# A change to a kernel

A Trainium2 kernel in raw Bass. Each change is traced through the code before it is run; then its result is given, and at the end why.

## The inputs

From the reference program:

~~~python
D_MODEL = 1024
BATCH = 1
SEQ = 512
DEPTH = 1
CHUNK = 64
Q_BLOCK = 128
A_HEADS = 8
A_HEAD_DIM = 64
A_WIDTH = A_HEADS * A_HEAD_DIM
B_HEADS = 8
B_Q_RANK = 256
B_KV_RANK = 128
B_NOPE = 64
B_ROPE = 32
B_V_DIM = 64
B_WIDTH = B_HEADS * B_V_DIM
ROPE_BASE = 10000.0
FFN_HIDDEN = 2816
NORM_EPS = 1e-6
NEG_INF = -1e30
IN_SIZES = (A_WIDTH, A_WIDTH, A_WIDTH, A_HEADS, B_Q_RANK, B_KV_RANK, B_ROPE, D_MODEL, D_MODEL)
IN_WIDTH = 3 * A_WIDTH + A_HEADS + B_Q_RANK + B_KV_RANK + B_ROPE + 2 * D_MODEL
NSA_HEADS = 16
NSA_KV_GROUPS = 2
NSA_HEADS_PER_GROUP = NSA_HEADS // NSA_KV_GROUPS
NSA_HEAD_DIM = 64
CMP_BLOCK = 32
CMP_STRIDE = 16
CMP_HIDDEN = 256
SLC_BLOCK = 64
SLC_TOPN = 16
WINDOW = 512
ROPE_THETA = 500000.0
ROPE_DIM = NSA_HEAD_DIM // 4
FORCED_SCORE = 1.0e4
RET_HEADS = 8
RET_KEY_DIM = 64
RET_VAL_DIM = 128
RET_CHUNK = 128
RET_ROPE_THETA = 10000.0
D_FF = 2816
EPS = 1e-6
GN_EPS = 1e-5
NEG_INF_2 = -1e30
NSA_Q_W = NSA_HEADS * NSA_HEAD_DIM
D_IN = sum(IN_WIDTHS)
def setup_inputs(seed=0):
    out = dict(first_inputs(seed))
    for name, value in second_inputs(seed + 1).items():
        if name != "x":
            out[name + "_2"] = value
    return out
def setup_inputs(seed=0):
    import zlib
    import numpy as np
    out = dict(_drawn_inputs(seed))
    spreads = {}
    factors = {'q_a_norm_g': 8.0,
     'kv_a_norm_g': 6.924,
     'b_gate': 8.0,
     'ffn1_norm_2': 5.867,
     'mix_norm_2': 4.389,
     'cmp_pos_emb_2': 52.201,
     'ret_gn_gain_2': 23.613,
     'ffn2_norm_2': 20.52,
     'final_norm_2': 22.416}
    for name, (base, spread) in spreads.items():
        noise = np.random.default_rng([zlib.crc32(name.encode()), seed]).standard_normal(out[name].shape)
        drawn = base * np.exp(spread * noise) if base else spread * noise
        out[name] = __import__('jax').numpy.asarray(drawn.astype(out[name].dtype))
    for name, factor in factors.items():
        out[name] = (out[name] * factor).astype(out[name].dtype)
    return out
~~~

## The kernel

This version passes the check below. Parts that the changes do not touch are left out, as marked.

~~~python
from contextlib import ExitStack
import numpy as np
import concourse.bass as bass
from concourse import mybir
P = 128
D = 1024
S = 512
KT = D // P
TB = S // P
FF = 2816
FT = FF // P
RING = 4
# ... lines 13 to 52 left out
def build_program(nc, stream, xt, cols, tables, rows, decays, pos, w2, out):
    top = ExitStack()
    with top:
# ... lines 56 to 133 left out
        def mm3(to, a_hi, a_lo, b_hi, b_lo, start=True, stop=True):
# ... lines 135 to 137 left out
        def mm2(to, both, first, second, start=True, stop=True):
            nc.tensor.matmul(to, both, first, start=start, stop=False, skip_group_check=True)
            return nc.tensor.matmul(to, both, second, start=False, stop=stop, skip_group_check=True)
        def tile_chunk(slot, to, b_hi, b_lo, at=0, tiles=KT, normed=None):
# ... lines 142 to 180 left out
        def joint_gains(dve):
# ... lines 182 to 186 left out
            nc.vector.tensor_scalar(weights, weights, EPS, None, ALU.add).then_inc(gains_made, 1)
# ... lines 188 to 191 left out
        ffn_sems = {k: sem(f"ffn_{k}") for k in ("scaled", "silu", "product", "hi", "lo", "x", "done")}
# ... lines 193 to 216 left out
        def feed_forward(name, factor, gain, source_done, banks_free, joint=None, closing=None, opened=None):
# ... lines 218 to 273 left out
            def pe_part(pe):
# ... lines 275 to 347 left out
                def down(j, k, start, stop, i=0, n=0):
                    pe.wait_ge(s["lo"], k + (b + 3))
                    slot = ready(pe, first_down, j, i, n)
                    for o in (range(KT) if stop else DOWN_ORDER):
# ... lines 352 to 358 left out
                        if stop and o < KT - 1:
                            last.then_inc(s["done"], 1)
# ... lines 361 to 377 left out
                for o in range(KT):
# ... lines 379 to 384 left out
                    if o < KT - 1:
                        end.then_inc(s["done"], 1)
# ... lines 387 to 544 left out
            def dve_part(dve):
# ... lines 546 to 552 left out
                for k in range(1, KT):
# ... lines 554 to 556 left out
                    nc.vector.tensor_tensor(total_sq, squares[:, 0, :] if k == 1 else total_sq, squares[:, k % 4, :],
                                            ALU.add).then_inc(m["added"], 1)
# ... lines 559 to 577 left out
                def joined(to, bank, n):
                    nc.vector.tensor_tensor(to, banks[bank][:, 0:H], snaps[:, n], ALU.add).then_inc(c["gated"], 1)
                def seven(i, q, more):
# ... lines 581 to 606 left out
                    if joint and q == 1 and more:
                        dve.wait_ge(f["square"], i + 1)
                        dve.wait_ge(f["added"], i + 1)
                        nc.vector.tensor_tensor(fin_r[:], banks[3][:], fin_r[:], ALU.add).then_inc(f["added"], 1)
# ... lines 611 to 650 left out
                for k in range(KT):
                    if k < KT - 1:
                        dve.wait_ge(s["done"], done_before + k + 1)
                    else:
                        finished(dve, first_down, FT - 1)
                    nc.vector.scalar_tensor_tensor(x[:, k, :], banks[k][:], factor, x[:, k, :],
                                                   ALU.mult, ALU.add).then_inc(s["x"], 1)
# ... lines 658 to 681 left out
            def squares_to(dve, k):
# ... lines 683 to 685 left out
                nc.vector.tensor_tensor(total_sq, squares[:, 0, :] if k == 1 else total_sq, squares[:, k % 4, :],
                                        ALU.add).then_inc(m["added"], 1)
            def pool_part(pool):
# ... lines 689 to 691 left out
                def sums(i, q):
                    pool.wait_ge(raw_in[q], 32 * i + (raw_loaded + 32))
                    a11, a12, a21, a22 = (raw_of(n, i, q) for n in (S2, S4, S3, S1))
                    nc.gpsimd.tensor_tensor(a22, a21, a22, ALU.add).then_inc(c["sum"], 1)
# ... lines 696 to 837 left out
        def attention(q_raw, k_raw, v_raw, y_tile, scale, latent, fg):
# ... lines 839 to 951 left out
            def joined(dve, h):
# ... lines 953 to 955 left out
                nc.vector.tensor_tensor(y1[r, to, :], y1[r, to, :], banks[6 + h % 2][r, :], ALU.add).then_inc(s["out"], 1)
# ... lines 957 to 981 left out
            def biased(dve, h):
                for place_of, qb in enumerate(SCORE_ORDER):
# ... lines 984 to 990 left out
                    nc.vector.tensor_tensor_reduce(prob[:, h % 2, scores_rows(qb)], score_bank(qb), bias, 1.0, -3.0e38,
                                                   ALU.add, ALU.max, top_s[:, n:n + 1]).then_inc(s["biased"], 1)
# ... lines 993 to 1040 left out
        def mixer1():
# ... lines 1042 to 1167 left out
            def act_part(act):
# ... lines 1169 to 1252 left out
                def between_b(act, h):
                    for k in ({4: (0, 1), 5: (2, 3), 6: (4, 5), 7: (6,)}.get(h, ())):
# ... lines 1255 to 1261 left out
            def dve_part(dve):
# ... lines 1263 to 1282 left out
                for j in range(8):
# ... lines 1284 to 1292 left out
                    if j == 3:
                        step(nc.vector.tensor_scalar(rope_c[r, :], rope_s[r, :], 1.0 / TWO_PI[3], MAGIC, ALU.mult, ALU.add))
                        step(nc.vector.tensor_scalar(rope_c[r, :], rope_c[r, :], MAGIC, None, ALU.subtract))
                    if 4 <= j < 7:
                        step(nc.vector.scalar_tensor_tensor(rope_s[r, :], rope_c[r, :], -TWO_PI[j - 4], rope_s[r, :],
                                                            ALU.mult, ALU.add))
                    if j == 7:
                        step(nc.vector.tensor_scalar(rope_s[r, :], rope_s[r, :], -PI_BELOW, PI_BELOW, ALU.max, ALU.min))
                for j in range(3):
# ... lines 1302 to 1307 left out
                    if j == 1:
                        step(nc.vector.tensor_scalar(rope_c[r, :], rope_c[r, :], -1.0, HALF_PI, ALU.mult, ALU.add))
# ... lines 1310 to 1317 left out
                nc.vector.tensor_scalar(forget[0:8, 0, :], forget[0:8, 0, :], col[0:8, COLS["bf"]:COLS["bf"] + 1], None,
                                        ALU.add).then_inc(a["f_dve"], 1)
# ... lines 1320 to 1336 left out
                step(nc.vector.tensor_tensor(y1[r, 7, :], y1[r, 7, :], rope_t[r, :], ALU.add))
# ... lines 1338 to 1379 left out
            def pool_part(pool):
                for k in range(1, KT):
# ... lines 1382 to 1384 left out
                    nc.gpsimd.tensor_tensor(total_sq, squares[:, 0, :] if k == 1 else total_sq, squares[:, k % 4, :],
                                            ALU.add).then_inc(m["added"], 1)
# ... lines 1387 to 1427 left out
                def between_b(pool, h):
                    for k in ({4: (0, 1), 5: (2, 3), 6: (4, 5), 7: (6,)}.get(h, ())):
# ... lines 1430 to 1474 left out
        def merge_one():
# ... lines 1476 to 1528 left out
            def dve_part(dve):
# ... lines 1530 to 1539 left out
                for j in range(KT):
                    ahead(low_part, dve, fo, j)
                    finished(dve, fo, j)
                    nc.vector.tensor_tensor(x[:, j, :], x[:, j, :], banks[j % 4][:], ALU.add).then_inc(s["x"], 1)
            def pool_part(pool):
# ... lines 1545 to 1549 left out
                for T in range(KT):
# ... lines 1551 to 1553 left out
                    nc.gpsimd.tensor_tensor(m1_temp(T, 0), m1_temp(T, 0), m1_temp(T, 1), ALU.add).then_inc(s["sum"], 1)
# ... lines 1555 to 1558 left out
        nsa_s = sb("nsa_s", [P, S], F32, A0 + 2 * K)
# ... lines 1560 to 1573 left out
        nqk = sb("nqk", [P, 12, S], F32, A0 + 32 * K)
        nv = sb("nv", [P, TB, 256], F32, A0 + 56 * K)
        swapped = sb("swapped", [P, 2, S], F32, A0 + 92 * K)
# ... lines 1577 to 1633 left out
        def mixer2(n_mix2, x_done, last_sum, recip_done, opened):
# ... lines 1635 to 1639 left out
            def tables_in(pool):
# ... lines 1641 to 1643 left out
                for tile in (nsa_c, nsa_s, ret_c, ret_s, cmp_c, cmp_s, cmp_add, cmp_keep):
# ... lines 1645 to 1689 left out
            q = {k: sem(f"b2_q_{k}") for k in ("swapped", "sines", "out", "done")}
# ... lines 1691 to 1772 left out
                        last = nc.tensor.matmul(banks[4 + kv][:, 0:256], both, w_lo[:, slot, w], start=False,
                                                stop=k == 15, skip_group_check=True)
                    last.then_inc(used, 1)
                kq_chunk(8)
                folded(1)
                nsa_first[0](pe)
                kq_chunk(9)
                compressed_v()
            def act_part(act):
                def gelus(kv):
                    act.wait_ge(t["pre"], kv + 1)
                    for half in range(2):
                        before = banks[6 + kv][:, 64 * half:64 * half + 64]
                        if kv == 0:
                            nc.scalar.activation(hidden_k[:, half, :], before, ACT.Gelu_apprx_tanh
                                                 ).then_inc(t["gelu"], 1)
                        else:
                            nc.scalar.activation(
                                hidden_v[:, half].rearrange("p g (f n) -> p g f n", f=4),
                                before.rearrange("p (g o n) -> p g o n", g=2, o=1).to_broadcast([P, 2, 4, 32]),
                                ACT.Gelu_apprx_tanh).then_inc(t["gelu"], 1)
                def blocks_high(kv):
                    act.wait_ge(t["blk"], 8 * (kv + 1))
                    nc.scalar.activation(blk_parts[:, kv, :, 0, :], blk[:, kv], ACT.Copy).then_inc(t["hi"], 1)
                ahead(high_part, act, fv, 1)
                blocks_high(0)
                ahead(high_part, act, fg, 0)
                finished(act, fg, 0)
                nc.scalar.activation(gate_fm[0:48, :], banks[3][0:48, :], ACT.Sigmoid).then_inc(t["gate"], 1)
                for c in range(8):
                    if c == 2:
                        blocks_high(1)
                    ahead(high_part, act, fm, 2 * c)
                    if c == 7:
                        act.wait_ge(t["kc"], 4)
                        high_kc(0)
                    ahead(high_part, act, fm, 2 * c + 1)
                    if c == 4:
                        gelus(0)
                    if c == 5:
                        act.wait_ge(t["lo"], 2)
                        act.wait_ge(q["done"], 5)
                        high_q(0)
                        act.wait_ge(k_twice, 64)
                        high_k(0)
                    if c == 6:
                        act.wait_ge(t["v"], 4)
                        high_v(0)
                    if c == 7:
                        cross_q(act, 0)
                ahead(high_part, act, fk, 0)
                gelus(1)
                nsa_first[1](act)
                ahead(high_part, act, fk, 1)
                act.wait_ge(t["kc"], 5)
                high_vc(0)
            def dve_part(dve):
                dve.sem_inc(q["out"], 4)
                dve.wait_ge(*ck_done)
                dve.wait_ge(consts_made, 3)
                ahead(low_part, dve, fv, 0)
                for to, part, emb in block_sums(0):
                    nc.vector.tensor_tensor(to, part, emb, ALU.add).then_inc(t["blk"], 1)
                ahead(low_part, dve, fv, 1)
                finished(dve, fv, 1)
                for tb in range(TB):
                    nc.vector.tensor_copy(nv[:, tb, :], banks[4 + tb][:, 0:256]).then_inc(t["v"], 1)
                ahead(low_part, dve, fg, 0)
                dve.wait_ge(t["tables"], 128)
                nc.vector.tensor_tensor(fold, ident[:, 0:64], ident[:, 64:P], ALU.add)
                for n in range(10):
                    if n == 9:
                        nsa_first[2](dve)
                    if n in (4, 8):
                        kv = n // 4 - 1
                        finished(dve, fm, 2 * n - 1)
                        nc.vector.tensor_copy(pre[:, kv, :], banks[4 + kv][:, 0:256]).then_inc(t["hid"], 1)
                    if n == 9:
                        nsa_first[3](dve)
                    for c in ((2 * n, 2 * n + 1) if n < 8 else (0,) if n == 8 else ()):
# ... lines 1853 to 1863 stand in the diff
                            last = nc.vector.tensor_tensor(nqk[r, 2 * n + 8 + g, :], bank[r, :], nsa_c[r, :], ALU.mult)
                        last.then_inc(q["out"], 1)
                    if n == 0:
                        dve.wait_ge(t["gate_t"], 1)
                        nc.vector.tensor_copy(gates[:], banks[6][:, 0:192].rearrange("p (t h) -> p t h", t=TB)
                                              ).then_inc(t["gates"], 1)
                    if n == 3:
                        centring(dve)
                    if n == 6:
                        dve.wait_ge(t["kv"], 1)
                        nc.vector.stream_shuffle(kc_sw[:], banks[6][:, 128:192], SWAP8).then_inc(t["kc"], 1)
                        nc.vector.tensor_tensor(kc_raw[:], banks[6][:, 128:192], cmp_c[:], ALU.mult).then_inc(t["kc"], 1)
                        dve.wait_ge(t["kc"], 1)
                        nc.vector.tensor_tensor(kc_sw[:], kc_sw[:], cmp_s[:], ALU.mult).then_inc(t["kc"], 1)
                        dve.wait_ge(t["kc"], 3)
                        nc.vector.tensor_tensor(kc_raw[:], kc_raw[:], kc_sw[:], ALU.add).then_inc(t["kc"], 1)
                ahead(low_part, dve, fk, 1)
                dve.wait_ge(t["kv"], 3)
                nc.vector.tensor_copy(vc_raw[:], banks[6][:, 192:448].rearrange("p (g d) -> p g d", g=2)
                                      ).then_inc(t["kc"], 1)
            def pool_part(pool):
                def blocks_low(kv):
                    pool.wait_ge(t["hi"], kv + 1)
                    nc.gpsimd.tensor_tensor(blk_parts[:, kv, :, 1, :], blk[:, kv], blk_parts[:, kv, :, 0, :],
                                            ALU.subtract).then_inc(t["lo"], 1)
                blocks_low(0)
                pool.wait_ge(*ck_done)
                for n, (to, part, emb) in enumerate(block_sums(1)):
                    pool.wait_ge(t["blk"], 8 + n)
                    nc.gpsimd.tensor_tensor(to, part, emb, ALU.add).then_inc(t["blk"], 1)
                pool.wait_ge(t["blk"], 16)
# ... lines 1895 to 1909 stand in the diff
                                                    ALU.add).then_inc(q["done"], 1)
                        for g in range(2):
                            r, other, tile = slice(64 * g, 64 * g + 64), slice(64 - 64 * g, P - 64 * g), 2 * n + 8 + g
                            pool.wait_ge(q["done"], 2 * n + g + 1)
                            pool.dma_start(nqk[other, tile, :], nqk[r, tile, :]).then_inc(k_twice, 16)
                    if n == 2:
                        nc.gpsimd.memset(cpad[:], 0.0).then_inc(t["pad"], 1)
                    if n == 5:
                        low_q(pool, 0)
                        low_k(pool, 0, 0)
                    if n == 6:
                        low_kc(pool, 0, 4)
                    if n == 7:
                        finished(pool, fm, 7)
                        low_v(pool, 0)
                low_vc(pool, 0)
            prepare = (act_part, pe_part, dve_part, pool_part)
            return [cmp, prepare, nsa_out[:4]], nsa_out[4]
        def sparse_attention(start):
            s = {k: sem(f"nsa_{k}") for k in ("k_hi", "k_lo", "v_hi", "v_lo", "q_hi", "q_lo", "q_done", "guard",
                                              "c_dve", "c_exp", "c_turned", "c_hi", "c_lo", "zero",
                                              "cleared", "r_swapped", "r_sines", "r_done", "rv_turned", "rv_hi", "rv_lo")}
            s.update({k: att_sems[k] for k in ("scored", "biased", "negated", "exp", "inverse", "scaled", "turned", "hi", "lo",
                                               "summed", "half", "out")})
            z = atts
            fn = FIRST["b2_nsa"]
            UNITS = 32
            units = [(0, 0), (0, 1), (1, 0), (1, 1)]
            def summed_by(unit):
                return 18 * (unit // 4) + (5, 9, 14, 18)[unit % 4]
            lower, upper = slice(0, 64), slice(64, P)
            def k_ready(g, part):
                return 6 if g == 0 else {"kc": 8, 0: 10, 1: 12}[part]
            t, q, k_twice = start
            first_act, first_pool, first_pe, retain = retention(s)
            NORDER = range(TB)
            AT_C = (banks[0][:, 0:NC], banks[0][:, NC + P:2 * NC + P], banks[1][:, 0:NC], banks[1][:, NC + 3 * P:2 * NC + 3 * P])
            def keys(tile, m, r=slice(0, P), width=S):
                return tile[r, NC + m * S:NC + m * S + width]
            def rows_bank(qb):
                return (banks[0][:, NC:NC + P], banks[0][:, 2 * NC + P:2 * NC + 3 * P], banks[1][:, NC:NC + 3 * P],
                        banks[2][:])[qb]
            def rows_with_windows(qb):
                return (banks[0][:, 0:NC + P], banks[0][:, NC + P:2 * NC + 3 * P], banks[1][:, 0:NC + 3 * P])[qb]
            def score(pe, U):
                j, m = units[U % 4]
                if U % 16 < 2:
                    pe.wait_ge(s["k_lo"], k_ready(U // 16, m))
                if U % 4 == 0:
                    pe.wait_ge(s["q_done"], 2 * (U // 4 + 1))
                for n, qb in enumerate(NORDER):
                    at_least(pe, s["biased"], 4 * (U - 1) + max(n, 1) + 1, z["biased"])
                    at, width = slice(qb * P, (qb + 1) * P), (qb + 1) * P
                    if m == 0 and qb < TB - 1:
                        last = mm2(rows_with_windows(qb), nq[:, j, at], nk_a[:, 0:NC + width], nk_b[:, 0:NC + width])
                    else:
                        last = mm2(rows_bank(qb), nq[:, j, at], keys(nk_a, m, width=width), keys(nk_b, m, width=width))
                    if m == 0 and qb == TB - 2:
                        last = mm2(AT_C[TB - 1], nq[:, j, (TB - 1) * P:S], kc_a, kc_b)
                    last.then_inc(s["scored"], 1)
            def first_scores(pe):
                pe.wait_ge(q["out"], 12)
                score(pe, 0)
            def pe_part(pe):
                pe.wait_ge(s["zero"], 1)
                def turn(U, kb):
                    at_least(pe, s["lo"], 4 * U + kb - 1, z["lo"])
                    for qb in range(kb, TB):
                        if kb == 0:
                            pe.wait_ge(s["scaled"], 4 * U + qb + 1 + z["scaled"])
                        last = nc.tensor.transpose(banks[4 + kb % 2][:, (qb - kb) * P:(qb - kb + 1) * P],
                                                   nprob[:, U % 2, OFF[qb] + kb * P:OFF[qb] + (kb + 1) * P], ident[:])
                    last.then_inc(s["turned"], 1)
                def values(U, kb):
                    m = units[U % 4][1]
                    pe.wait_ge(s["lo"], 4 * U + kb + 1 + z["lo"])
                    at = slice(KOFF[kb], KOFF[kb + 1])
                    mm2(banks[6][:, kb * P:S], nvs[:, kb, m, :], npt_hi[:, at], npt_lo[:, at], False,
                        m == 1 and kb == TB - 1).then_inc(s["summed"], 1)
                def compressed_turn(i, j):
# ... lines 1990 to 2043 left out
            def high_k(g, sets=(0, 1)):
                for m in sets:
                    k = nqk[:, g + 8 + 2 * m, :]
# ... lines 2047 to 2058 left out
            def high_q(i):
                for j in range(2):
                    r = halves(j)[0]
                    nc.scalar.activation(nq[r, j, :], nqk[r, i, :], ACT.Copy).then_inc(s["q_hi"], 1)
# ... lines 2063 to 2067 left out
            def low_q(pool, i):
# ... lines 2069 to 2071 left out
                for j in range(2):
                    r = halves(j)[0]
                    pool.wait_ge(s["q_hi"], 2 * i + j + 1)
                    nc.gpsimd.tensor_tensor(q_low[r, :], nqk[r, i, :], nq[r, j, :], ALU.subtract).then_inc(s["q_lo"], 1)
                    pool.wait_ge(s["q_lo"], 2 * i + j + 1)
            def low_k(pool, g, base, sets=(0, 1)):
                for m in sets:
                    k = nqk[:, g + 8 + 2 * m, :]
# ... lines 2080 to 2112 left out
            def act_part(act):
# ... lines 2114 to 2157 left out
                act.wait_ge(q["done"], 12)
# ... lines 2159 to 2210 left out
            def compressed_sums(dve, i, j):
                dve.wait_ge(s["scored"], 4 * (4 * i + 2 * j) + 3 + z["scored"])
                near = banks[0][:, 0:2 * (NC + P)].rearrange("p (t w) -> p t w", w=NC + P)[:, :, 0:NC]
                step(dve, i, j, nc.vector.tensor_tensor(csc[:, j, 0:2], near, cmp_add[:, 0:2], ALU.add), 1, False)
                for qb in (2, 3):
                    step(dve, i, j, nc.vector.tensor_tensor(csc[:, j, qb], AT_C[qb], cmp_add[:, qb], ALU.add), qb, qb == 3)
# ... lines 2217 to 2219 left out
            def biased(dve, U):
                for place_of, qb in enumerate(NORDER):
# ... lines 2222 to 2227 left out
                    nc.vector.tensor_tensor_reduce(nprob[:, U % 2, scores_rows(qb)], rows_bank(qb),
                                                   bias_tri[:, S - width:S], 1.0, -3.0e38, ALU.add, ALU.max,
# ... lines 2230 to 2256 left out
            def dve_part(dve):
# ... lines 2258 to 2264 left out
                def joined(i, j):
# ... lines 2266 to 2268 left out
                    nc.vector.tensor_tensor(a_raw[r, i, :], a_raw[r, i, :], banks[6][r, :], ALU.add).then_inc(s["out"], 1)
# ... lines 2270 to 2276 left out
                def compressed_scale(i, j):
# ... lines 2278 to 2280 left out
                    step(dve, i, j, nc.vector.tensor_reduce(total_c, csc[:, j], AX.X, ALU.add), 7)
# ... lines 2282 to 2323 left out
            def pool_part(pool):
                pool.wait_ge(q["done"], 12)
                for i in range(8):
# ... lines 2327 to 2338 left out
                    nc.gpsimd.tensor_tensor(r_qk[:, i, :], r_qk[:, i, :], r_swap[:], ALU.add).then_inc(s["r_done"], 1)
# ... lines 2340 to 2346 left out
        def retention(nsa):
            s = {k: sem(f"ret_{k}") for k in ("staged_hi", "staged_lo", "scored", "weighted", "hi", "lo", "summed",
                                              "out", "square", "var", "root", "recip", "done", "gated", "cleared")}
# ... lines 2350 to 2430 left out
            def act_part(act):
# ... lines 2432 to 2437 left out
                def rooted(h):
                    act.wait_ge(s["var"], h + 1)
                    at_least(act, s["done"], h)
# ... lines 2441 to 2459 left out
                for h in range(HEADS):
# ... lines 2461 to 2475 left out
                    for k in A_TILES.get(h, ()):
# ... lines 2477 to 2494 left out
            def dve_part(dve, joined):
# ... lines 2496 to 2505 left out
                def normalise(h):
# ... lines 2507 to 2511 left out
                    nc.vector.scalar_tensor_tensor(r_raw[:, h, :], r_raw[:, h, :], col[:, at:at + 1], gn_r[:], ALU.mult,
                                                   ALU.mult).then_inc(s["done"], 1)
                    dve.wait_ge(gr_in, 16)
                    dve.wait_ge(s["done"], h + 1)
# ... lines 2516 to 2532 left out
            def pool_part(pool):
# ... lines 2534 to 2539 left out
                for h in range(HEADS):
# ... lines 2541 to 2546 left out
                    for k in A_TILES.get(h, ()):
# ... lines 2548 to 2570 left out
        def merge_two(ret, r_low):
# ... lines 2572 to 2619 left out
            def dve_part(dve):
# ... lines 2621 to 2631 left out
                for j in range(KT):
                    ahead(low_part, dve, fo, j)
                    finished(dve, fo, j)
                    nc.vector.tensor_tensor(x[:, j, :], x[:, j, :], banks[j % 4][:], ALU.add).then_inc(s["x"], 1)
            def pool_part(pool):
# ... lines 2637 to 2648 left out
                for T in range(KT):
# ... lines 2650 to 2652 left out
                    nc.gpsimd.tensor_tensor(m2_temps[:, T, 0, :], m2_temps[:, T, 0, :], m2_temps[:, T, 1, :],
                                            ALU.add).then_inc(s["sum"], 1)
# ... lines 2655 to 2834 left out
~~~

## The check

Each version is built for the chip and then run in the instruction-level simulator with its race detector on. The run must end, and the outputs must be finite and agree with the reference within bounds. A version can fail by a data race, a semaphore race, a deadlock, NaN or inf, wrong values, a read of memory that it has not written, or a refusal by the build. The simulator fills memory that was never written with NaN and refuses most reads of bytes that still belong to an earlier tile.

## Change 1, to the kernel above

~~~diff
--- before.py
+++ after.py
@@ -1853,11 +1853,18 @@
                         ahead(low_part, dve, fm if n < 8 else fk, c)
                     finished(dve, *place_of(n))
                     if n >= 2:
-                        dve.wait_ge(q["done"], {2: 2, 3: 4}.get(n, n + 1))
+                        dve.wait_ge(q["done"], 2 if n == 2 else n + 2)
                     bank = bank_of(n)
                     nc.vector.stream_shuffle(swapped[:, n % 2, :], bank[:], SWAP8).then_inc(q["swapped"], 1)
                     if n >= 2:
                         nc.vector.tensor_tensor(nqk[:, n - 2, :], bank[:], nsa_c[:], ALU.mult).then_inc(q["out"], 1)
+                        dve.wait_ge(q["swapped"], n + 1)
+                        nc.vector.tensor_tensor(swapped[:, n % 2, :], swapped[:, n % 2, :], nsa_s[:],
+                                                ALU.mult).then_inc(q["sines"], 1)
+                        dve.wait_ge(q["out"], n + 5)
+                        dve.wait_ge(q["sines"], n + 1)
+                        nc.vector.tensor_tensor(nqk[:, n - 2, :], nqk[:, n - 2, :], swapped[:, n % 2, :],
+                                                ALU.add).then_inc(q["done"], 1)
                     else:
                         for g in range(2):
                             r = slice(64 * g, 64 * g + 64)
@@ -1895,15 +1902,12 @@
                 for n in range(10):
                     if n == 2:
                         blocks_low(1)
-                    pool.wait_ge(q["swapped"], n + 1)
-                    nc.gpsimd.tensor_tensor(swapped[:, n % 2, :], swapped[:, n % 2, :], nsa_s[:],
-                                            ALU.mult).then_inc(q["sines"], 1)
-                    pool.wait_ge(q["out"], n + 5)
-                    pool.wait_ge(q["sines"], n + 1)
-                    if n >= 2:
-                        nc.gpsimd.tensor_tensor(nqk[:, n - 2, :], nqk[:, n - 2, :], swapped[:, n % 2, :],
-                                                ALU.add).then_inc(q["done"], 1)
-                    else:
+                    if n < 2:
+                        pool.wait_ge(q["swapped"], n + 1)
+                        nc.gpsimd.tensor_tensor(swapped[:, n % 2, :], swapped[:, n % 2, :], nsa_s[:],
+                                                ALU.mult).then_inc(q["sines"], 1)
+                        pool.wait_ge(q["out"], n + 5)
+                        pool.wait_ge(q["sines"], n + 1)
                         for g in range(2):
                             r, tile = slice(64 * g, 64 * g + 64), 2 * n + 8 + g
                             nc.gpsimd.tensor_tensor(nqk[r, tile, :], nqk[r, tile, :], swapped[r, n % 2, :],
~~~

### Trace

1. Hunk by hunk.
   - DVE wait: for n >= 2 the `q["done"]` wait changes from `{2: 2, 3: 4}.get(n, n + 1)` to `2 if n == 2 else n + 2`.
   - DVE body for n >= 2 gains a wait on `q["swapped"]`, a multiply of `swapped[:, n % 2, :]` by `nsa_s` (inc `sines`), waits on `out` and `sines`, and an add into `nqk[:, n - 2, :]` (inc `done`).
   - Pool loop: the waits, the multiply and the adds now run only under `if n < 2`. The n >= 2 add is removed, with its four kinds of wait. The loop still runs to 9 for `blocks_low(1)`, the `cpad` memset, `low_q`, `low_k`, `low_kc` and `low_v`.

2. Counts of `done`. Pool adds two per trip at n = 0 and n = 1 (the `for g in range(2)` loop, each trip followed by `pool.wait_ge(q["done"], 2 * n + g + 1)`), so 4 in all. DVE adds one per trip at n = 2..9, so 8. The total is 12, which agrees with `act.wait_ge(q["done"], 12)`. The new DVE wait at n = 3 is 5 = 4 + 1, at n = 6 it is 8 = 4 + 4, and at n = 9 it is 11 = 4 + 7. Each asks for everything up to the preceding trip, so no wait is out of reach.

3. Is the slot of `swapped` free when the DVE shuffles into it? At n = 2 the slot is 0, last read by the two n = 0 pool adds. `done` >= 2 is met by exactly those, because no DVE increment of `done` precedes it. At n = 3 the slot is 1, last read by the n = 1 pool adds, and 5 takes all four pool increments plus the DVE's own. Later slots were last read by the DVE, with a completed `done` wait. The slots are protected.

4. Same-engine dependencies on the DVE. The Trainium skill's VectorE page warns that the DRAIN does not make a same-engine read-after-write safe. Shuffle to multiply has `dve.wait_ge(q["swapped"], n + 1)`: at n = 2 that is 3, and `swapped` is incremented only by DVE shuffles. The cosine product to the add has `out` >= n + 5: at n = 2 that is 7. The opening `dve.sem_inc(q["out"], 4)` plus one per trip gives 4 + 3 = 7. Multiply to add has `sines` >= n + 1, at n = 2 that is 3. The operands are all F32 SBUF tiles on full partitions, legal for the DVE, and `nsa_s` comes in under `t["tables"]` 128, which the DVE awaited before the loop.

5. Who increments `sines` now? Pool at n = 0 and n = 1, DVE at n = 2..9. Before, Pool alone did, in its own order. Question: can the DVE's n = 2 increment arrive before Pool's n = 1 increment? The DVE's path to that multiply is `finished(dve, *place_of(2))`, `done` >= 2, the shuffle, and `swapped` >= 3. `done` >= 2 says that both n = 0 pool adds are complete. It says nothing of Pool's n = 1 multiply, which is issued after that point or alongside it.

6. Run that interleaving. Pool finishes n = 0: `sines` = 1, `done` = 2. Pool at n = 1 has `swapped` >= 2 met and starts its multiply on slot 1. The DVE sees `done` = 2, shuffles into slot 0, passes `swapped` >= 3 and multiplies slot 0, incrementing `sines`. Pool stands at `pool.wait_ge(q["sines"], 2)`. The value 2 can come from Pool's own n = 1 multiply or from the DVE's n = 2 multiply; nothing printed orders the two. A different engine's increment can therefore satisfy the wait that guards `swapped[r, 1, :]`, and the pool add can be released before its operand is written. The Trainium skill's GPSIMD page states that consecutive Pool instructions need a semaphore wait when one core reads what another wrote; here the wait that stands for the dependency no longer identifies its producer.

7. Does an unprinted line close it? `finished(dve, *place_of(2))` waits for PE work, and the PE's bank waits are left out. The banks of n = 0 and n = 1 are read by the DVE's own shuffle and products, so a bank handoff needs those reads complete, not Pool's `sines`. No printed line leads from Pool's n = 1 multiply to the DVE's n = 2 multiply.

8. The same question for `done`. The DVE's n = 2 add follows `sines` >= 3, which does require both pool multiplies plus its own. It does not require the n = 1 pool adds. Pool at n = 1, g = 0 runs its add and then `pool.wait_ge(q["done"], 3)` before `pool.dma_start(nqk[other, tile, :], nqk[r, tile, :])`. With `done` = 2 from n = 0, the DVE's n = 2 increment alone makes 3. The DMA then could read `nqk[0:64, 10, :]` while the add is unfinished. Likewise the wait for 4 at g = 1 can be met by one pool and one DVE increment. A second wait with ambiguous increments, and a possible data race behind it.

9. Readers elsewhere. `act.wait_ge(q["done"], 5)` before `high_q(0)` takes all of pool's 4 and the DVE's first, because the DVE's n = 3 increment is itself behind `done` >= 5. That is sound. `act.wait_ge(k_twice, 64)` still counts four DMAs of 16. On Pool, `low_q(pool, 0)` at n = 5 waits on `s["q_hi"]`, which follows that ACT wait.

10. Pool loses pacing for n >= 2, so Pool can reach the `cpad` memset and `low_kc` earlier. The placement of `cpad` and the body of `low_kc` are left out, and no printed line shows a clash. `finished(pool, fm, 7)` still stands before `low_v`. No cycle appears among the `q` semaphores: in them, within this loop, the DVE needs Pool only for its first four `done` and two `sines`, and Pool needs the DVE only for shuffles 1 and 2 and products up to `out` = 6.

11. Ranking. The arithmetic agrees, and on a schedule where Pool is prompt the values would be right. The firm fault is that `sines` and `done` now have two unordered incrementing engines while Pool's n = 1 waits (`sines` 2, `done` 3 and 4) can be met by either. The `sines` wait comes first. The data races at the pool add and the DMA follow from those ambiguous waits. The forecast is a semaphore race reported by the race detector.

Verdict before the run: it fails with a semaphore race (chance of passing: 8 in 100).

### Result

The version failed with a semaphore race.

~~~text
SemaphoreRace: DVE (I-15528) increments semaphore 211:b2_q_sines from 2 to 3 and is not ordered after Pool (I-18605)'s wait for it >= 2, which can be met by Pool (I-18602) (incremented it to 2) and also by this update: on hardware the wait may pass after either.
~~~

## Trying a fix

Steps 5 and 6 found it: Pool I-18605 is the n = 1 wait for `sines` >= 2, I-18602 its multiply, and DVE I-15528 the n = 2 multiply. A repair can put all Pool `done` increments before the DVE's n = 2 work, covering step 8's waits too.

~~~diff
--- before.py
+++ after.py
@@ -1854,5 +1854,5 @@
                     finished(dve, *place_of(n))
                     if n >= 2:
-                        dve.wait_ge(q["done"], 2 if n == 2 else n + 2)
+                        dve.wait_ge(q["done"], n + 2)
                     bank = bank_of(n)
                     nc.vector.stream_shuffle(swapped[:, n % 2, :], bank[:], SWAP8).then_inc(q["swapped"], 1)
~~~

At n = 2 the DVE now waits for `done` >= 4, which only Pool's four adds supply. The last two follow Pool's `sines` wait, so I-15528 comes after it; the DVE's first `done` increment comes after those counted for 3 and 4. In the `q` semaphores, within this loop, Pool needs only products up to `out` = 6, so no cycle shows. The remaining risk is Pool's lost pacing: left-out bodies at n = 2, 5, 6 and 7 may have leaned on it. Chance of passing: 82 in 100.

The patched version passed the check.

The run, not on a chip, confirms that `n + 2` cures the reported race; no message tested step 8's `done` waits alone. The wait also holds the n = 2 shuffle and cosine product, giving up their overlap with Pool's n = 1 adds, so "the DVE's n = 2 work" is too wide: the multiply needed only Pool's second `sines` increment before it, and only the DVE's add needed Pool's four `done` increments. Pool also needs `swapped` = 2, not "only products". At n = 2 no body is left out: `blocks_low` and the `cpad` memset are printed; the placement of `cpad` is not.

## Why change 1 failed

By the race detector's rule, an increment that a wait did not count but that could meet it in place of a counted one must come after that wait or after the increments that it counted. Before the change Pool alone incremented `sines` and `done`, in its own order.

A chip could be harmed (not run). At g = 1 the Pool add starts at partition 64, so its cores differ from those that wrote these partitions in the multiply started at 0. The GPSIMD page says such a read needs a completion wait, and an early DVE increment would defeat it.

The trace in hindsight. The forecast was right, by the right cause; steps 5 and 6 decided it. Steps 1, 2 and 8 hold a false or loose detail. Step 1 has "with its four kinds of wait"; the removed n >= 2 Pool path has three: `swapped`, `out` and `sines`. Steps 2 and 8 put a wait for `done` after each Pool add, but the adds and the waits stand in two separate `for g in range(2)` loops, so both adds are queued before the first wait. The waits for 3 and 4 are ambiguous all the same, and the totals (12 `done`, `out` 7, `done` 5 sound) recount correctly. Steps 7 and 10 rested on left-out lines; the message bears step 7 out, since no left-out line gives the missing order, and for step 10 the pass shows no clash in the patched version only. Step 8's `done` fault is in no message.

To carry over. When part of a loop moves to another engine but keeps incrementing the same semaphore, check from the handover trip on that each increment by the new engine is ordered after every wait, on any engine, that does not count it, or after the increments that the wait counts.
